# A change to a kernel

A Trainium2 kernel in raw Bass. Each change is traced through the code before it is run; then its result is given, and at the end why.

## The inputs

From the reference program:

~~~python
D_MODEL = 1024
BATCH = 1
SEQ = 256
DEPTH = 2
GRID_W = 64
CTX_LEN = 256
N_Q_HEADS = 8
N_KV_HEADS = 2
HEAD_DIM = 64
ATTN_WIDTH = N_Q_HEADS * HEAD_DIM
KV_WIDTH = N_KV_HEADS * HEAD_DIM
Q_BLOCK = 128
ROPE_THETA = 10000.0
POOL_WINDOWS = (2, 4, 8, 16)
N_POOL_GROUPS = 4
POOL_GROUP_DIM = 128
POOL_WIDTH = N_POOL_GROUPS * POOL_GROUP_DIM
MIX_IN_WIDTH = ATTN_WIDTH + 2 * KV_WIDTH + POOL_WIDTH
MIX_OUT_WIDTH = ATTN_WIDTH + POOL_WIDTH
CONV_WIDTH = D_MODEL
CONV_K = 3
N_EXPERTS = 16
EXPERT_FF = 1024
CAPACITY_FACTOR = 2
NORM_EPS = 1e-6
DEEPNORM_ALPHA = (2 * DEPTH) ** 0.25
DEEPNORM_BETA = (8 * DEPTH) ** -0.25
H_A = 8
NOPE = 64
ROPE_D = 32
V_A = 64
Q_LORA = 256
KV_LORA = 128
W_A = H_A * V_A
H_B = 8
HD_B = 64
W_B = H_B * HD_B
H_C = 8
HD_C = 64
W_C = H_C * HD_C
DECAY_LORA = 64
AAA_LORA = 64
MV_LORA = 32
SHIFT_COLS = 3 * W_C + DECAY_LORA + AAA_LORA
RWKV_DECAY_SCALE = 0.606531
GN_EPS = 64e-5
EPS = 1e-6
NEG_INF = -1e30
IN_COLS = sum(IN_SIZES)
def setup_inputs(seed=0):
    out = dict(first_inputs(seed))
    for name, value in second_inputs(seed + 1).items():
        if name != "x":
            out[name + "_2"] = value
    return out
def setup_inputs(seed=0):
    import zlib
    import numpy as np
    out = dict(_drawn_inputs(seed))
    spreads = {}
    factors = {'ctx': 8.0,
     'c_ctx': 3.175,
     'b_mod': 5.926,
     'q_norm_g': 8.0,
     'k_norm_g': 8.0,
     'pool_scale': 8.0,
     'mla_qa_g_2': 8.0,
     'mla_kva_g_2': 8.0,
     'mla_q_g_2': 8.0,
     'mla_knope_g_2': 8.0,
     'mla_krope_g_2': 8.0,
     'fox_q_g_2': 8.0,
     'fox_k_g_2': 8.0,
     'rwkv_k_k_2': 4.613,
     'rwkv_lnx_g_2': 6.202,
     'rwkv_lnx_b_2': 6.457}
    for name, (base, spread) in spreads.items():
        noise = np.random.default_rng([zlib.crc32(name.encode()), seed]).standard_normal(out[name].shape)
        drawn = base * np.exp(spread * noise) if base else spread * noise
        out[name] = __import__('jax').numpy.asarray(drawn.astype(out[name].dtype))
    for name, factor in factors.items():
        out[name] = (out[name] * factor).astype(out[name].dtype)
    return out
~~~

## The kernel

This version passes the check below. Parts that the changes do not touch are left out, as marked.

~~~python
from contextlib import ExitStack
import numpy as np
import concourse.bass as bass
from concourse import mybir
F32 = mybir.dt.float32
U32 = mybir.dt.uint32
ALU = mybir.AluOpType
ACT = mybir.ActivationFunctionType
AX_X = mybir.AxisListType.X
P = 128
T = 256
TT = T // P
D = 1024
KD = D // P
E = 16
# ... lines 16 to 18 left out
HALF = 512
# ... lines 20 to 26 left out
SLOT = 8 * HALF
# ... lines 28 to 30 left out
LEVELS = 6
H2 = 8
FILL = {"lora": 8, "kk_sum": 12, "rk_sum": 6, "tok": 6, "level": 3, "w1": 4, "gh": 6, "y0": 6, "move1": 5, "move2": 5,
        "read": 5, "gn_mean": 6, "gn_sum": 12}
FILL_POINTS = ["lora", "kk_sum", "rk_sum", "tok"] + ["level"] * (LEVELS - 1) + ["w1", "gh", "y0", "move1", "move2", "read",
# ... lines 36 to 42 left out
def _put(parts, offsets, name, a):
    a = np.asarray(a, np.float32)
    a = a.reshape(a.shape[0], -1)
    full = np.zeros((P, a.shape[1]), np.float32)
    full[:a.shape[0]] = a
    offsets[name] = (sum(x.shape[1] for x in parts), a.shape[1])
    parts.append(full)
def common_tables():
    parts, at = [], {}
    _put(parts, at, "ident", np.eye(P))
    _put(parts, at, "head_ones", np.kron(np.eye(2), np.ones((64, 64))))
    _put(parts, at, "ones", np.ones((P, P)))
    strip = np.arange(P) % 32
    _put(parts, at, "sum_row0", np.repeat((strip == 0)[:, None], P, 1))
    _put(parts, at, "sum_cols", np.stack([strip == 0, strip == 1], 1))
    _put(parts, at, "eps", np.full((P, 1), EPS))
    _put(parts, at, "gn_eps", np.full((P, 1), GN_EPS))
    return np.concatenate(parts, 1), at
def first_tables():
    parts, at = [], {}
# ... lines 63 to 66 left out
    _put(parts, at, "swap", swap)
    inv = np.float32(10000.0) ** (-np.arange(0, 32, 2, dtype=np.float32) / np.float32(32))
    row, col = np.arange(T) // 64, np.arange(T) % 64
    ang = np.concatenate([row[:, None].astype(np.float32) * inv, col[:, None].astype(np.float32) * inv], 1)
    ang = np.tile(np.repeat(ang, 2, 1).T, (2, 1))
    _put(parts, at, "cos", np.cos(ang))
    _put(parts, at, "sin", np.sin(ang))
    band = np.zeros((TT, P, 4, T))
    for g, w in enumerate((2, 4, 8, 16)):
# ... lines 76 to 80 left out
    _put(parts, at, "band", band.transpose(1, 0, 2, 3))
    _put(parts, at, "iota", np.repeat(np.arange(T)[None], P, 0))
    _put(parts, at, "token", np.stack([np.arange(P), np.arange(P) + P], 1))
    _put(parts, at, "own_expert", np.kron(np.eye(E), np.ones((1, CAP))))
    return np.concatenate(parts, 1), at
def second_tables():
    parts, at = [], {}
# ... lines 88 to 91 left out
    _put(parts, at, "swap", swap)
    inv = np.float32(10000.0) ** (-np.arange(0, 32, 2, dtype=np.float32) / np.float32(32))
    ang = (np.arange(T, dtype=np.float32)[:, None] * inv).T
# ... lines 95 to 97 left out
    _put(parts, at, "cos", c)
    _put(parts, at, "sin", s)
    causal = np.where(np.arange(P)[None] <= np.arange(P)[:, None], 0.0, NEG)
    _put(parts, at, "causal", np.concatenate([causal, np.zeros((P, P)), causal], 1))
    i, t = np.arange(P)[:, None] % CH, np.arange(CH)[None]
    _put(parts, at, "upper", np.concatenate([i < t, i <= t], 1))
    _put(parts, at, "neg_pair", -1.0 * ((i // 2 == t // 2) & (i > t)))
    _put(parts, at, "neg_pair_t", -1.0 * ((i // 2 == t // 2) & (i < t)))
    _put(parts, at, "ident64", i == t)
# ... lines 107 to 112 stand in the diff
    _put(parts, at, "right", np.concatenate([-8.0 * (row >= FF + H2), 1.0 * (row // H2 == FF // H2)], 1))
    _put(parts, at, "carry", np.repeat((np.arange(2 * T)[None] % CH != 0), P, 0))
    return np.concatenate(parts, 1), at
def param_columns(inp=None):
    f = (lambda n: inp[n]) if inp is not None else (lambda n: None)
    parts, at = [], {}
    def col(name, a, tiles, rows=P):
        a = np.zeros((tiles, rows), np.float32) if a is None else np.asarray(a).reshape(tiles, rows)
        _put(parts, at, name, a.T)
# ... lines 122 to 128 left out
    two = lambda a: None if a is None else np.tile(a, 2)
# ... lines 130 to 133 left out
    for layer in range(2):
# ... lines 135 to 139 left out
        kn, kr = g("mla_knope_g"), g("mla_krope_g")
        col(f"mk_g{layer}", None if kn is None else np.concatenate([kn, kr]), 1, 96)
# ... lines 142 to 153 left out
    def up(self, *key):
        self.value += 1
        self.marks[key] = self.value
        return self.handle, 1
    def at(self, *key):
        return self.handle, self.marks.get(key, 1)
# ... lines 160 to 174 left out
MOD_BEHIND = (("early", 0, 1), ("early", 1, 2), ("late", 0, 2), ("late", 2, 4), ("late", 4, 6), ("late", 6, 6))
MOD_ORDER = [c for g in MOD_GROUPS.values() for c in g]
MOD_GATES = [c for c in MOD_ORDER if c[1] // 2 in (2, 5)]
def weight_stream(w):
# ... lines 179 to 183 left out
    def modulation(group, first=0, end=None):
        for layer, j in MOD_GROUPS[group][first:end]:
            add(("mod", layer, j), rows(w["w_mod"][layer, :, j * HALF:(j + 1) * HALF]))
    modulation("front")
    for layer in range(2):
        if layer == 0:
            for j, (a, b) in enumerate(((0, 512), (512, 768), (768, 1280))):
# ... lines 191 to 195 left out
            for j in range(2):
                add(("mix_out", 0, j), rows(w["w_mix_out"][0, :, j * HALF:(j + 1) * HALF]))
        else:
            for n, j in enumerate((2, 4, 3, 5, 0, 1)):
                add(("conv_in", j), rows(w["w_conv_in"][0, :, j * HALF:(j + 1) * HALF]))
                modulation(*MOD_BEHIND[n])
            for j in range(2):
                add(("mix_out", 1, j), rows(w["w_conv_out"][0, :, j * HALF:(j + 1) * HALF]))
        for s in range(3 * KD * NG):
            add(("expert", layer, s), None)
    for layer in range(2):
        wi = w["w_in_2"][layer]
        for j in range(3):
            add(("in", layer, "rkv", j), rows(wi[:, SH + j * HALF:SH + (j + 1) * HALF]))
        add(("in", layer, "lora"), rows(wi[:, SH + 3 * HALF:SH + 3 * HALF + P]))
        add(("in", layer, "gate_c"), rows(wi[:, G_C:G_C + HALF]))
        add(("in", layer, "gate_a"), rows(wi[:, G_A:G_A + HALF]))
        add(("in", layer, "gate_b"), rows(wi[:, G_B:G_B + HALF]))
        def merge(b, j):
            a = MG + b * D + j * HALF
            add(("in", layer, "merge", b, j), rows(wi[:, a:a + HALF]))
# ... lines 217 to 220 left out
        add(("in", layer, "fq"), rows(wi[:, F_Q:F_Q + HALF]))
        add(("uq", layer), rows(w["mla_w_uq_2"][layer]))
        add(("in", layer, "fk"), rows(wi[:, F_K:F_K + HALF]))
        add(("ukv", layer), rows(w["mla_w_ukv_2"][layer]))
        add(("in", layer, "fv"), rows(wi[:, F_V:F_V + HALF]))
# ... lines 226 to 230 left out
        for j in range(2):
            add(("out", layer, j), rows(w["w_out_2"][layer][:, j * HALF:(j + 1) * HALF]))
    return order
def two_block_program(nc, w, out, marks, order):
    number = {key: n for n, (key, _) in enumerate(order)}
# ... lines 236 to 240 left out
    for n, (key, _) in enumerate(order):
# ... lines 242 to 249 left out
        before = latest.get(place[n])
# ... lines 251 to 258 left out
    tab_at, first_at, second_at, par_at = (f()[1] for f in (common_tables, first_tables, second_tables, param_columns))
    n_tab, n_first, n_second, n_par = (w[n].shape[1] for n in ("tables", "tables_first", "tables_second", "params"))
    with ExitStack() as ctx:
        def sb(name, cols, dt=F32):
            return ctx.enter_context(nc.sbuf_tensor(name, [P, cols], dt))
        ring = sb("ring", RING * SLOT)
        h_t = sb("h", TT * D)
        h = h_t[:, :].rearrange("p (a d) -> p a d", a=TT)
        ln_t = sb("ln", 2 * D)
        ln = ln_t[:, :].rearrange("p (a d) -> p a d", a=2)
# ... lines 269 to 275 stand in the diff
        ps_t = ctx.enter_context(nc.psum_tensor("ps", [P, 8 * HALF], F32))
        def bank(b, n=HALF):
            return ps_t[:, b * HALF:b * HALF + n]
        def T1(name):
            o, n = tab_at[name]
            return tab[:, o:o + n]
        def T2(name, which=first_at):
            o, n = which[name]
            return tab2[:, o:o + n]
# ... lines 285 to 332 left out
        parts = (small_t[:, 640:1152], sc.take(512))
# ... lines 334 to 347 left out
        ff.update(wk=Scratch().take(256), di=Scratch(1024).take(512, E), dg=Scratch(1536).take(512, E), ut=Scratch(4096).take(2048, KD))
# ... lines 349 to 351 left out
        modcol_t = sb("modcol", 128)
# ... lines 353 to 380 left out
        rw = {}
# ... lines 382 to 385 left out
        rw.update(gb=sg.take(1024, 4, 2), gk=sg.take(1024, 4, 2))
        rw.update(eL=sc.take(512), kr=sc.take(1024, 2, 2, 2))
        b0 = sc.top
        rw.update(bt=sc.take(512, 2), kt=sc.take(512, 2), bh=sc.take(512, 2), kh=sc.take(512, 2), bonus=sc.take(512))
        rw.update(inv=sc.take(1024, 2, 2, 4))
        g0 = sc.top
        rw.update(prod=sc.take(512, 2, 4), lev0=sc.take(512, 4, 2), wk=sc.take(1024, 4, 2), v_tok=sc.take(512, 4, 2),
                  bh_tok=sc.take(512, 4, 2), kh_tok=sc.take(512, 4, 2), y=sc.take(512, 2), z=sc.take(512, 2),
                  odd=sc.take(256, 2, 2), even=sc.take(384, 3, 2), state=sc.take(256, 2, 2))
# ... lines 395 to 400 stand in the diff
        pairs = [(jj, tt) for tt in range(2) for jj in range(2)]
        sc = Scratch(low)
        at2 = dict(oa=oa, ob=gate_t[:, D:2 * D].rearrange("p (j t) -> p j t", j=4), cq=sc.take(512, 2), ckv=sc.take(256),
                   q=sc.take(2048, 8), k=sc.take(2048, 8), v=sc.take(1024, TT), fq=sc.take(1024, 4), fk=sc.take(1024, 4),
                   fv=sc.take(1024, TT), sq=sc.take(1024, 2), sd=sc.take(1024, 2))
        ff_at = sc.top
        at2.update(xn=sc.take(512), t1=sc.take(512), t2=sc.take(512), score=sc.take(768, 2), prob=sc.take(768, 2),
                   prob_t=sc.take(768, 2), stat=sc.take(64), right=sc.take(256))
        at2["left"] = at2["sq"][:, :, 0:T]
# ... lines 410 to 413 left out
        assert n_second + 1024 <= tab2.shape[1]
        def merge_gate(b, i):
# ... lines 416 to 421 left out
            return tab2[:, n_second + i * 2 * T:n_second + (i + 1) * 2 * T].rearrange("p (j t) -> p j t", j=2)
# ... lines 423 to 439 left out
        def woven_by(step):
            return sum((NORM_FILL + ATT_FILL)[:step + 1]) // (2 * KD)
# ... lines 442 to 462 left out
        def unit_source(s):
# ... lines 464 to 467 left out
            o = unit_bank(s) * HALF + (T if s == 2 else 0)
            return ps_t[r0:r1, o:o + n]
# ... lines 470 to 485 left out
        def _(sp):
            n = 0
            while n < len(order):
                key, shape = order[n]
                if key[0] == "expert":
# ... lines 491 to 498 left out
                    continue
                if occupant[n] is not None:
                    sp.wait_ge(used, occupant[n] + 1)
                elif n >= widened:
                    sp.wait_ge(*consumed(("mix_in", 2)))
                    sp.wait_ge(*S("norm_dve").at("out", ("first", 2)))
# ... lines 505 to 509 left out
                if key == ("mix_in", 1):
                    sp.dma_start(tab2[:, 0:n_first], w["tables_first"]).then_inc(loaded("tables_first")[0], 16)
# ... lines 512 to 517 left out
        def _(act):
# ... lines 519 to 526 left out
            def mod_part(l, j):
# ... lines 528 to 530 left out
                A(parts[mod_half((l, j))], bank(mod_bank((l, j))), ACT.Copy).then_inc(*S("mod_act").up("part", l, j))
            def turned(name, dst, a, scale, bias):
                act.wait_ge(*S("turn_pe").at(name, a, 0))
                for k in range(4):
                    src = bank(4 + 2 * a)[:, k * P:(k + 1) * P]
                    if bias is None:
                        A(dst[:, k, a * P:(a + 1) * P], src, ACT.Copy, scale=scale(k)).then_inc(*S("turn_act").up(name, a, k))
# ... lines 538 to 551 left out
            def attention0():
# ... lines 553 to 555 left out
                for w_ in range(10):
# ... lines 557 to 568 left out
                    if 1 <= w_ <= 8:
                        for hh in range(2):
# ... lines 571 to 574 left out
                            A(m0["prob_t"][:, hh], bank((6, 3)[hh]), ACT.Copy).then_inc(*Sa.up("prob_t", 0, v))
# ... lines 576 to 590 left out
            def ffn(l):
# ... lines 592 to 599 left out
                with act.Fori(0, NG) as g:
# ... lines 601 to 605 left out
                    A(ff["hg"], ps_t[:, 0:2 * HALF], ACT.Silu).then_inc(*Sx.up("silu"))
                    for b in range(2):
                        act.wait_ge(*Spx.turn(g, "turned", b))
                        A(ff["ht"][:, 4 * b:4 * b + 4], bank(6 + b).rearrange("p (k n) -> p k n", k=4), ACT.Copy
# ... lines 610 to 623 left out
            def second(l):
# ... lines 625 to 631 left out
                for n in range(4):
# ... lines 633 to 636 left out
                    if n < 3:
                        src = ps_t[:, 2 * n * HALF:(2 * n + 2) * HALF].rearrange("p (j t) -> p j t", j=4)
                        A(s2["raw"][:, n % 2, :, 1:257], src, ACT.Copy).then_inc(*Sa.up("raw", l, n))
                    else:
                        A(s2["raw"][:, 1, 0, 1:257], bank(6, T), ACT.Copy).then_inc(*Sa.up("raw", l, n))
# ... lines 642 to 644 left out
                if l:
                    act.wait_ge(*Sp.at("v_down"))
                    A(s2["vd"][0:32], bank(2, T)[0:32], ACT.Copy).then_inc(*Sa.up("v_down"))
# ... lines 648 to 654 left out
            def recurrence(l, p):
# ... lines 656 to 683 left out
                act.wait_ge(*Sv.at("kk_floor", *K))
                A(rw["tmp"], rw["tmp"], ACT.Ln).then_inc(*Sa.up("kk_log", *K))
                act.wait_ge(*Sa.at("kk_log", *K))
                A(rw["tmp"], rw["tmp"], ACT.Exp, scale=-0.5).then_inc(*Sa.up("kk_rs", *K))
                act.wait_ge(*Sv.at("exponents", *K))
                A(rw["eN"], rw["L"], ACT.Exp, scale=-1.0).then_inc(*Sa.up("eN", *K))
                A(rw["eLm"], rw["eLm"], ACT.Exp).then_inc(*Sa.up("eLm", *K))
                A(rw["eL"], rw["L"], ACT.Exp).then_inc(*Sa.up("eL", *K))
# ... lines 692 to 697 stand in the diff
                      ).then_inc(*Sa.up("tok", *K, i))
                filled(3)
                for n in range(1, LEVELS):
                    for hh in range(2):
                        act.wait_ge(*Sp.at("step", *K, n, hh))
                        A(rw["prod"][:, hh], bank(2 + hh, 256).rearrange("p (r n) -> p r n", r=4), ACT.Copy
                          ).then_inc(*Sa.up("step", *K, n, hh))
                    filled(3 + n)
                act.wait_ge(*Sp.at("w1", *K))
                A(rw["wk"][:, :, :, 0:64], bank(4).rearrange("p (r h n) -> p r h n", r=4, h=2), ACT.Copy).then_inc(*Sa.up("w1", *K))
# ... lines 708 to 710 left out
                for c in range(2):
                    A(rw["y"].rearrange("p j (a c t) -> p c (j a) t", a=2, c=2)[:, c], bank(c, T).rearrange("p (r t) -> p r t", r=4),
                      ACT.Copy).then_inc(*Sa.up("y0", *K, c))
                act.wait_ge(*Sp.at("carried", *K, 0))
                A(rw["even"], bank(5, 384).rearrange("p (x j n) -> p x j n", x=3, j=2), ACT.Copy).then_inc(*Sa.up("even", *K))
                act.wait_ge(*Sp.at("carried", *K, 1))
                A(rw["odd"], bank(4, 256).rearrange("p (x j n) -> p x j n", x=2, j=2), ACT.Copy).then_inc(*Sa.up("odd", *K))
# ... lines 718 to 728 left out
            def attention_parts(l):
# ... lines 730 to 748 left out
                def forget_gate():
                    rows = slice(FF, FF + 2 * H2)
# ... lines 751 to 767 left out
            def woven(l, step):
                for n in range(woven_by(step - 1) if step > 0 else 0, woven_by(step) if step >= 0 else 0):
# ... lines 770 to 774 left out
                    elif key[2] == "fv":
                        A(dst, bank(fill_bank(n)), ACT.Copy).then_inc(*S("weave_act").up(l, n))
                    else:
                        A(dst, bank(fill_bank(n)).rearrange("p (j t) -> p j t", j=2), ACT.Copy).then_inc(*S("weave_act").up(l, n))
            def attention2(l):
# ... lines 780 to 782 left out
                for u in range(17):
# ... lines 784 to 792 left out
                    if u >= 1:
# ... lines 794 to 797 left out
                        A(at2["prob_t"][:, v % 2], bank(4 + v % 2, 384), ACT.Copy).then_inc(*Sa.up("prob_t", 1, l, v))
# ... lines 799 to 802 left out
            act.dma_start(small_t[:, 0:512].rearrange("p (g d) -> p g d", g=4),
                          w["w_pool_grp"].rearrange("p (g d) -> p g d", g=4)).then_inc(loaded("small")[0], 16)
            act.wait_ge(*S("mod_dve").at("columns", 0, 1))
            for i, (n, x) in enumerate((("x_t", "ut"), ("ctx_t", "uc"))):
# ... lines 807 to 811 left out
            for u in range(3):
                norm(("first", u), consumed(("mix_in", 0)) if u == 1 else S("mix_pe").at("qk", u), bank((0, 1, 3)[u]), P, 512, 64, m0)
# ... lines 814 to 816 left out
            for g in range(4):
                act.wait_ge(*S("pool_pe").at("mean", g))
                A(m0["pooled"][:, g], bank(4 + g % 2, T), ACT.Copy).then_inc(*S("pool_act").up("mean", g))
# ... lines 820 to 836 left out
        def _(pe):
            M = nc.tensor.matmul
            def mod_fold(l, j):
                m, half = j // 2, j % 2
# ... lines 841 to 957 left out
            def attention0():
                Sa, Sp, Sv = S("att_act"), S("att_pe"), S("att_dve")
                chunks = MOD_GROUPS["attention"]
                pe.wait_ge(*S("norm_dve").at("out", ("first", 2)))
# ... lines 962 to 1006 left out
            def pool0():
                Sp = S("pool_pe")
                band = T2("band").rearrange("p (a g t) -> p a g t", a=TT, g=4)
                pe.wait_ge(*loaded("small"))
# ... lines 1011 to 1039 left out
            def mixer1():
# ... lines 1041 to 1043 left out
                first = ("conv_in", 2)
                turn("mix1", h, 0, ready)
                turned("mix1", 0)
                pe.wait_ge(*has_landed(first))
# ... lines 1048 to 1050 left out
                by_halves(0, slot(first), ut, 1).then_inc(used, 1)
                mod_fold(*early[0])
                for n, j in enumerate((2, 4, 3, 5, 0, 1)):
# ... lines 1054 to 1072 left out
                    group, first, end = MOD_BEHIND[n]
                    for c in MOD_GROUPS[group][first:end]:
                        mod_fold(*c)
            def ffn(l):
# ... lines 1077 to 1114 left out
                with pe.Fori(0, NG) as g:
# ... lines 1116 to 1141 left out
                    for a in range(TT):
                        for half in range(2):
                            mm = M(bank(2 * a + half), ff["put_g"][:, a * P:(a + 1) * P], ff["ye"][:, half * HALF:(half + 1) * HALF],
# ... lines 1145 to 1147 left out
            def second(l):
                Sa, Sp, Sv = S("second_act"), S("second_pe"), S("second_dve")
                ht = s2["ht"]
                first = ("in", l, "rkv", 0)
                for a in range(TT):
                    turn(f"sec{l}", xn_tok, a, lambda a: Sv.at("normed", l, a))
                    turned(f"sec{l}", a)
                    if a == 0:
                        pe.wait_ge(*has_landed(first))
                    mm = by_halves(0, slot(first), ht, a)
                mm.then_inc(used, 1)
                def tiles(key, banks, lhs0=0, n=4):
                    for i in range(n):
                        mm = project(bank(banks[i // 2])[:, i % 2 * T:i % 2 * T + T],
# ... lines 1162 to 1186 left out
            def fill_tiles(l):
                for n, (key, i, _) in enumerate(fill_jobs(l)):
# ... lines 1189 to 1203 left out
            def weave_tiles(l):
                for n, (key, i, _) in enumerate(weave_jobs(l)):
# ... lines 1206 to 1224 left out
            def recurrence(l, p, lora, ht, filler):
                Sa, Sp, Sv, So = S("rwkv_act"), S("rwkv_pe"), S("rwkv_dve"), S("rwkv_pool")
                K = (l, p)
                halves = [slice(64 * c, 64 * c + 64) for c in range(2)]
# ... lines 1229 to 1243 left out
                pe.wait_ge(*Sa.at("kk_sq", *K))
                M(bank(2), T1("head_ones"), rw["tmp"], start=True, stop=True).then_inc(*Sp.up("kk_sum", *K))
                fill("kk_sum")
                pe.wait_ge(*Sv.at("rk", *K, 1))
                pe.wait_ge(*Sv.at("kk_floor", *K))
                M(bank(3), T1("head_ones"), rw["tmp"], start=True, stop=True).then_inc(*Sp.up("rk_sum", *K))
                fill("rk_sum")
                if l:
# ... lines 1252 to 1270 stand in the diff
                       lambda tt, jj: rw["kr"][:, jj, tt, 0])
                for i in range(4):
                    if i == 1:
                        pe.wait_ge(*So.at("hats", *K, 1))
                    if i >= 2:
                        pe.wait_ge(*Sa.at("tok", *K, i - 2))
                    for r, (jj, tt) in enumerate(pairs):
                        mm = nc.tensor.transpose(bank(4 + i % 2)[:, r * P:(r + 1) * P], src[i](tt, jj), T1("ident"))
                    mm.then_inc(*Sp.up("tok", *K, i))
                    if i == 1:
                        pe.wait_ge(*Sv.at("gb", *K))
                        gram("kt", (0, 1), slice(0, 2)).then_inc(*Sp.up("gram_k", *K))
                fill("tok")
# ... lines 1284 to 1310 stand in the diff
                for r in range(4):
                    for hh in range(2):
                        for rows in halves:
                            q = 2 * r + hh
                            mm = M(bank(4)[rows, q * 64:q * 64 + 64], rw["gk"][rows, r, hh, 0:64], vt[rows, r, hh], start=True, stop=True)
                mm.then_inc(*Sp.up("w1", *K))
                fill("w1")
                pe.wait_ge(*Sa.at("w1", *K))
# ... lines 1319 to 1325 stand in the diff
                for r, (jj, tt) in enumerate(pairs):
                    for hh in range(2):
                        for c, rows in enumerate(halves):
                            cols = slice((2 * jj + tt) * 64, (2 * jj + tt) * 64 + 64)
                            M(bank(c, T)[halves[hh], cols], gh[rows, r, hh, 0:64], rw["gb"][rows, r, hh, 64:P], start=True, stop=False)
                            M(bank(c, T)[halves[hh], cols], vt[rows, r, hh], rw["gk"][rows, r, hh, 64:P], start=False, stop=True)
                for r, (jj, tt) in enumerate(pairs):
                    for hh in range(2):
                        for c, rows in enumerate(halves):
                            cols = slice((2 * jj + tt) * 64, (2 * jj + tt) * 64 + 64)
                            mm = M(bank(2 + c)[halves[hh], cols], gh[rows, r, hh, 64:P], rw["gb"][rows, r, hh, 64:P], start=True, stop=True)
                mm.then_inc(*Sp.up("y0", *K))
                def chunk(c, x, carry):
                    tt, rows = c // 2, halves[c % 2]
                    for r, (jj, tt_) in enumerate(pairs):
                        if tt_ != tt:
                            continue
                        for hh in range(2):
                            o = (2 * x + jj) * 64
                            dst = bank(4 if c % 2 else 5)[halves[hh], o:o + 64]
# ... lines 1346 to 1371 left out
                pe.wait_ge(*Sa.at("even", *K))
                pe.wait_ge(*Sa.at("odd", *K))
                pe.wait_ge(*Sv.at("z", *K))
                state = lambda c, jj, rows: rw["even"][rows, 1, jj] if c == 1 else rw["state"][rows, c - 2, jj]
                for c in range(1, 4):
                    if c > 1:
                        pe.wait_ge(*Sv.at("state", *K, c))
                    if c < 3:
                        for jj in range(2):
                            for rows in halves:
                                pm = rw["odd"][rows, 0, jj] if c == 1 else rw["even"][rows, 0, jj]
# ... lines 1383 to 1385 left out
                    for jj in range(2):
                        for rows in halves:
# ... lines 1388 to 1404 left out
            def attention_parts(l):
# ... lines 1406 to 1439 left out
                def swap2(s):
# ... lines 1441 to 1445 left out
                    M(bank(5, n)[r0:r1], T2("swap", second_at)[r0:r1, r0:r1], at2["xn"][r0:r1, 0:n], start=True, stop=True
# ... lines 1447 to 1494 left out
            def attention2(l, weaver):
                Sa, Sp, Sv = S("att_act"), S("att_pe"), S("att_dve")
                for u in range(18):
                    if u < 16:
# ... lines 1499 to 1508 left out
                        for a in range(TT):
# ... lines 1510 to 1512 left out
                            if u >= 8:
                                if a == 0:
                                    pe.wait_ge(*Sv.at("left", 1, l, u))
# ... lines 1516 to 1557 left out
        def _(ve):
# ... lines 1559 to 1692 left out
            def post_norm(l, part, ready, between):
# ... lines 1694 to 1697 left out
                for a in range(TT):
                    for half in range(2):
# ... lines 1700 to 1702 left out
                        ve.wait_ge(*ready(a, half))
# ... lines 1704 to 1709 left out
                        V.bn_stats(pn["st"][:, a, 6 * half:6 * half + 6], t).then_inc(*Sv.up("stats", *k))
# ... lines 1711 to 1761 left out
            def ffn(l):
                Sa, Sp, Sv = S("ffn_act"), S("ffn_pe"), S("ffn_dve")
                wk, vals, st = ff["wk"][0:E], ff["vals"][0:E], ff["st"]
# ... lines 1765 to 1776 left out
                V.tensor_copy(wk, bank(1, T)[0:E]).then_inc(*Sv.up("wk", l, 0))
                for r in range(4):
                    ve.wait_ge(*Sv.at("wk", l, r))
                    m8 = vals[:, 8 * r:8 * r + 8]
                    V.max(m8, wk).then_inc(*Sv.up("max8", l, r))
                    ve.wait_ge(*Sv.at("max8", l, r))
                    V.max_index(idx_u[0:E, 8 * r:8 * r + 8], m8, wk).then_inc(*Sv.up("index", l, r))
                    if r < 3:
                        ve.wait_ge(*Sv.at("index", l, r))
                        V.match_replace(wk, m8, wk, -1.0).then_inc(*Sv.up("wk", l, r + 1))
# ... lines 1787 to 1804 left out
                with ve.Fori(0, NG) as g:
# ... lines 1806 to 1810 left out
                    V.tensor_scalar(ff["put_g"], T2("iota"), ff["cols_g"][:, 0], ff["cols_g"][:, 1], ALU.is_equal, ALU.mult
# ... lines 1812 to 1814 left out
                    for b in range(2):
                        V.tensor_tensor(ff["hg"][:, b * HALF:(b + 1) * HALF], bank(2 + b), ff["hg"][:, b * HALF:(b + 1) * HALF],
                                        ALU.mult).then_inc(*Sx.up("hidden", b))
                    ve.wait_ge(used, g * (3 * KD) + (base + 3 * KD))
                    V.tensor_copy(ff["ye"], ps_t[:, 4 * HALF:6 * HALF]).then_inc(*Sx.up("ye"))
                    for a in range(TT):
                        ve.wait_ge(*Spx.turn(g, "y", a))
                        V.tensor_tensor(ff["acc"][:, a], ps_t[:, 2 * a * HALF:(2 * a + 2) * HALF], ff["acc"][:, a], ALU.add
# ... lines 1823 to 1830 left out
            def second(l):
# ... lines 1832 to 1839 left out
                for n in range(4):
# ... lines 1841 to 1845 left out
                    V.tensor_tensor(diff, raw[:, :, 0:T], raw[:, :, 1:T + 1], ALU.subtract).then_inc(*Sv.up("diff", l, n))
# ... lines 1847 to 1855 left out
                else:
                    ve.wait_ge(*Sv.at("mixed", l, 3))
                    V.tensor_tensor(s2["diff"], v_first, s2["rkv"][:, 2], ALU.subtract).then_inc(*Sv.up("towards"))
# ... lines 1859 to 1867 left out
            def recurrence(l, p):
# ... lines 1869 to 1871 left out
                half = lambda ap, jj: ap[:, jj * T:jj * T + T]
# ... lines 1873 to 1877 left out
                for jj in range(2):
                    if p == 0:
                        ve.wait_ge(*S("second_act").at("nu", 3) if l else S("second_act").at("raw", l, 3))
                    V.tensor_scalar(half(rw["kk"], jj), half(k, jj), PC(f"k_k{l}", 2 * p + jj), None, ALU.mult
# ... lines 1882 to 1887 left out
                V.tensor_tensor_scan(rw["L"], T2("carry", second_at), rw["lw"], 0.0, ALU.mult, ALU.add).then_inc(*Sv.up("L", *K))
                for jj in range(2):
                    V.tensor_scalar(half(rw["kmod"], jj), half(rw["a"], jj), 1.0, PC(f"k_a{l}", 2 * p + jj), ALU.subtract, ALU.mult
# ... lines 1891 to 1893 left out
                V.tensor_tensor(rw["eLm"], rw["L"], rw["lw"], ALU.subtract).then_inc(*Sv.up("before", *K))
                V.tensor_tensor(rw["eH"].rearrange("p (c t) -> p c t", c=8), chunks[:, :, CH - 1:CH].to_broadcast([P, 8, CH]), chunks,
                                ALU.subtract).then_inc(*Sv.up("exponents", *K))
# ... lines 1897 to 1904 left out
                for jj in range(2):
                    V.scalar_tensor_tensor(out=half(rw["tmp"], jj), in0=half(r, jj), scalar=PC(f"r_k{l}", 2 * p + jj),
                                           in1=half(rw["kmod"], jj), op0=ALU.mult, op1=ALU.mult).then_inc(*Sv.up("rk", *K, jj))
# ... lines 1908 to 1910 left out
                mul(flat(rw["bt"]), rw["a"], rw["eN"], "bt", *K)
                ve.wait_ge(*Sa.at("eLm", *K))
                mul(rw["kr"][:, :, :, 0], by_tile(rw["kk"]), by_tile(rw["eLm"]), "kq", *K)
                ve.wait_ge(*Sa.at("eL", *K))
                mul(rw["kr"][:, :, :, 1], by_tile(r), by_tile(rw["eL"]), "rq", *K)
                mul(flat(rw["kt"]), rw["kmod"], rw["eN"], "kt", *K)
                ve.wait_ge(*Sp.at("rk_sum", *K))
                mul(rw["bonus"], bank(3), v, "bonus", *K)
                upper = T2("upper", second_at).unsqueeze(1).unsqueeze(1).to_broadcast([P, 2, 4, P])
                small = lambda n: T2(n, second_at).unsqueeze(1).unsqueeze(1).to_broadcast([P, 2, 4, 64])
                grams = lambda n: ps_t[:, 0:2 * HALF].rearrange("p (h r n) -> p h r n", h=2, r=4)
                by_head = lambda ap: ap.rearrange("p r h n -> p h r n")
                inv = rw["inv"]
                ve.wait_ge(*So.at("hats", *K, 1))
                ve.wait_ge(*Sp.at("gram_b", *K))
# ... lines 1926 to 1934 stand in the diff
                    V.tensor_tensor(m, m, T2("ident64", second_at).unsqueeze(1).to_broadcast([P, 8, 64]), ALU.add
                                    ).then_inc(*Sv.up("inv", *K, 0, hh))
                ve.wait_ge(*Sp.at("gram_k", *K))
                V.tensor_tensor(by_head(rw["gk"]), grams("k"), upper, ALU.mult).then_inc(*Sv.up("gk", *K))
# ... lines 1939 to 1947 stand in the diff
                    V.tensor_scalar(gh[:, hh], bank(2 + hh).rearrange("p (r n) -> p r n", r=4), -1.0, None, ALU.mult
                                    ).then_inc(*Sv.up("gh", *K, hh))
                ve.wait_ge(*Sp.at("y0", *K))
                V.tensor_tensor(rw["z"].rearrange("p j (a c t) -> p c (j a) t", a=2, c=2),
                                ps_t[:, 2 * HALF:4 * HALF].rearrange("p (c x r t) -> p c x r t", c=2, x=2, r=4)[:, :, 0],
                                rw["kr"][:, :, :, 1].rearrange("p j a (c t) -> p c (j a) t", c=2), ALU.add).then_inc(*Sv.up("z", *K))
                stt, even, odd = rw["state"], rw["even"], rw["odd"]
                for c in (1, 2):
                    ve.wait_ge(*(Sv.at("state", *K, c) if c > 1 else Sa.at("odd", *K)))
                    for jj in range(2):
                        x = jj * T + c * CH + CH - 1
                        prior, carried = (even[:, 1, jj], odd[:, 1, jj]) if c == 1 else (stt[:, 0, jj], even[:, 2, jj])
# ... lines 1960 to 1978 left out
                for jj in range(2):
                    V.tensor_scalar(half(yf, jj), half(yf, jj), PC(f"lnx_g{l}", 2 * p + jj), PC(f"lnx_b{l}", 2 * p + jj),
# ... lines 1981 to 1988 left out
            def attention_parts(l):
                Sa, Sp, Sv = S("second_act"), S("second_pe"), S("second_dve")
                Nd = S("norm_dve")
                def norm2(s):
# ... lines 1993 to 2006 left out
                    elif s in ROPED:
# ... lines 2008 to 2013 left out
                        wide = lambda name: T2(name, second_at)[r0:r1].unsqueeze(1).to_broadcast([r1 - r0, tiles, T])
# ... lines 2015 to 2030 left out
                def forget_gate():
                    V.memset(at2["right"], 0.0).then_inc(*Sv.up("zero", l))
                    rows = slice(FF, FF + 2 * H2)
# ... lines 2034 to 2038 left out
                    V.tensor_tensor(f[:, 2], f[:, 1], f[:, 0], ALU.subtract).then_inc(*Sv.up("log_f", l))
                    ve.wait_ge(*Sv.at("log_f", l))
                    V.tensor_tensor_scan(f[:, 3], T1("ones")[rows, 0:1].to_broadcast([2 * H2, T]), f[:, 2], 0.0, ALU.mult, ALU.add
# ... lines 2042 to 2044 left out
                    right = T2("right", second_at)[rows]
                    V.tensor_scalar(at2["right"][rows], f[:, 3], right[:, 0:1], right[:, 1:2], ALU.mult, ALU.add).then_inc(*Sv.up("right", l))
# ... lines 2047 to 2055 left out
                for x, b in enumerate(BRANCHES):
# ... lines 2057 to 2077 left out
            def attention2(l):
# ... lines 2079 to 2082 left out
                def left(u):
                    ve.wait_ge(*Sv.at("left_zero", l, u % 2))
                    V.tensor_scalar(at2["left"][rows, u % 2], at2["ff"][rows, 3], T2("with_cum", second_at)[rows, u - 8:u - 7],
                                    T2("with_one", second_at)[rows, u - 8:u - 7], ALU.mult, ALU.add).then_inc(*Sv.up("left", *K, u))
                for i in range(2):
                    V.memset(at2["left"][:, i], 0.0).then_inc(*Sv.up("left_zero", l, i))
                for u in (8, 9):
                    left(u)
                for u in range(18):
                    if u < 16:
# ... lines 2093 to 2097 left out
                        V.scalar_tensor_tensor(out=sc_, in0=bank(u % 2, 384), scalar=96.0 ** -0.5 if u < 8 else 0.125,
                                               in1=T2("causal", second_at), op0=ALU.mult, op1=ALU.add).then_inc(*Sv.up("score", *K, u))
# ... lines 2100 to 2104 left out
                        if 8 <= u < 14:
                            left(u + 2)
# ... lines 2107 to 2128 left out
            for i, (n, x) in enumerate((("x_t", "ut"), ("ctx_t", "uc"))):
# ... lines 2130 to 2136 left out
            mixed = lambda l: lambda a, half: consumed(("mix_out", l, half)) if a else S("mix_pe").at("out", l, half)
            summed = lambda l: lambda a, half: S(f"expert{l}_dve").turn(NG - 1, "acc", a)
# ... lines 2139 to 2156 left out
        def _(po):
            G = nc.gpsimd
            def gate_bias(l, i):
                m = (2, 5)[i]
                if l:
                    po.wait_ge(*S("post_dve").at("weighed", 0, i, 1, 1))
                po.dma_start(gate[:, i], w["b_mod"][l:l + 1, m * D:(m + 1) * D].to_broadcast([P, D])
                             ).then_inc(loaded(f"gate_bias{i}")[0], 16)
            def ln_params(l, part, last):
                if last is not None:
                    po.wait_ge(*last)
                for i, n in enumerate(("ln_mix_g", "ln_mix_b") if part == 0 else ("ln_ffn_g", "ln_ffn_b")):
                    po.dma_start(ln[:, i], w[n][l:l + 1, :].to_broadcast([P, D])).then_inc(loaded("ln")[0], 16)
            def router(l):
                if l:
                    po.wait_ge(*S("ffn_pe").at("logits", 0))
                po.dma_start(small_t[:, 512:640], w["w_router"][l]).then_inc(loaded("router")[0], 16)
            def ffn(l):
                Sx = S(f"expert{l}_pool")
                base = number[("expert", l, 0)]
                po.wait_ge(*S("ffn_dve").at("pick", l, 1))
                Sx.open_loop()
                with po.Fori(0, NG) as g:
                    po.wait_ge(used, g * (3 * KD) + (base - KD))
                    G.tensor_copy(ff["pick_g"], ff["pick"][:, :, bass.ds(g * P, P)]).then_inc(*Sx.up("pick"))
                    po.wait_ge(*S("ffn_dve").at("cols", l))
                    po.wait_ge(used, g * (3 * KD) + (base + 1))
                    G.tensor_copy(ff["cols_g"], ff["cols"][:, :, bass.ds(g, 1)]).then_inc(*Sx.up("cols"))
                Sx.close_loop(NG)
            def second(l):
                Sv, So = S("second_dve"), S("second_pool")
                if l == 0:
                    po.wait_ge(*S("expert1_dve").turn(NG - 1, "put"))
                    po.dma_start(tab2[:, 0:n_second], w["tables_second"]).then_inc(loaded("tables_second")[0], 16)
                    po.wait_ge(*S("ffn_pe").at("logits", 1))
                else:
                    po.wait_ge(*S("rwkv_pe").at("lora", 0, 1))
                for dst, src in ((small_t[:, 0:512], w["rwkv_lora"][l]),
                                 (small_t[:, 512:640], w["rwkv_v_down_2"]),
                                 (small_t[0:32, 640:1152], w["rwkv_v_up_2"][0])):
                    po.dma_start(dst, src).then_inc(loaded("small2")[0], 16)
                for p in range(2):
                    K = (l, p)
                    Ra, Rp, Rv, Ro = S("rwkv_act"), S("rwkv_pe"), S("rwkv_dve"), S("rwkv_pool")
                    flat = lambda ap: ap.rearrange("p j t -> p (j t)")
                    po.wait_ge(*Ra.at("eH", *K))
                    po.wait_ge(*Rv.at("b", *K))
                    G.tensor_tensor(flat(rw["bh"]), rw["a"], rw["eH"], ALU.mult).then_inc(*Ro.up("hats", *K, 0))
                    G.tensor_tensor(flat(rw["kh"]), rw["kmod"], rw["eH"], ALU.mult).then_inc(*Ro.up("hats", *K, 1))
                    for n in range(1, LEVELS):
# ... lines 2207 to 2217 stand in the diff
            gate_bias(0, 1)
            po.wait_ge(*consumed(("mod", 0, 7)))
            ln_params(0, 0, None)
            router(0)
            gate_bias(1, 0)
            ffn(0)
            ln_params(0, 1, S("post_dve").at("h", 0, 0, 1))
            gate_bias(1, 1)
# ... lines 2226 to 2231 left out
def host_arrays(inp):
# ... lines 2233 to 2250 left out
    for m, name in enumerate(("w_exp_gate", "w_exp_up", "w_exp_down")):
# ... lines 2252 to 2268 left out
~~~

## The check

Each version is built for the chip and then run in the instruction-level simulator with its race detector on. The run must end, and the outputs must be finite and agree with the reference within bounds. A version can fail by a data race, a semaphore race, a deadlock, NaN or inf, wrong values, a read of memory that it has not written, or a refusal by the build. The simulator fills memory that was never written with NaN and refuses most reads of bytes that still belong to an earlier tile.

## Change 1, to the kernel above

~~~diff
--- before.py
+++ after.py
@@ -107,6 +107,7 @@
     for n in range(1, LEVELS):
         b = 2 ** n
         _put(parts, at, f"level{n}", (i // (2 * b) == t // (2 * b)) & (i // b + 1 == t // b))
+        _put(parts, at, f"level_t{n}", (i // (2 * b) == t // (2 * b)) & (t // b + 1 == i // b))
     row = np.arange(P)[:, None]
     _put(parts, at, "with_cum", 8.0 * (row == FF + np.arange(H2)[None]))
     _put(parts, at, "with_one", 1.0 * (row == FF + H2 + np.arange(H2)[None]))
@@ -269,7 +270,7 @@
         gate_t = sb("gate", 2 * D)
         gate = gate_t[:, :].rearrange("p (a d) -> p a d", a=2)
         tab = sb("tab", n_tab)
-        tab2 = sb("tab2", max(n_first, n_second))
+        tab2 = sb("tab2", max(n_first, n_second + 1024))
         par = sb("par", n_par)
         small_t = sb("small", 1152)
         arena = sb("arena", ARENA)
@@ -395,6 +396,7 @@
         rw["gh"] = Scratch(g0).take(1024, 4, 2)
         rw["lev1"] = Scratch(b0).take(512, 4, 2)
         rw["tmp2"] = rw["lw"]
+        rw["ga"] = rw["even"].rearrange("p x j n -> p (x j) n")[:, 0:4]
         assert sc.top <= 21760, sc.top
         keep = Scratch(21760)
         oa, gates_kept = keep.take(1024, 4), keep.take(2048, KD)
@@ -692,6 +694,8 @@
                 A(rw["eH"], rw["eH"], ACT.Exp).then_inc(*Sa.up("eH", *K))
                 for point in range(3):
                     filled(point)
+                act.wait_ge(*Sv.at("inv0", *K))
+                A(rw["ga"], bank(3)[:, T:2 * T].rearrange("p (r n) -> p r n", r=4), ACT.Copy).then_inc(*Sa.up("ga", *K))
                 for i, (n, c) in enumerate((("v_tok", 0), ("bh_tok", 0), ("kh_tok", 0), ("wk", 64))):
                     act.wait_ge(*Sp.at("tok", *K, i))
                     A(rw[n][:, :, :, c:c + 64], bank(4 + i % 2).rearrange("p (r h c) -> p r h c", r=4, h=2), ACT.Copy
@@ -1252,19 +1256,23 @@
                     pe.wait_ge(*S("second_dve").at("blend", 1))
                 pe.wait_ge(*Sv.at("kt", *K))
                 pe.wait_ge(*Sa.at("a", *K, 1))
-                def gram(x, banks, which, back=False):
+                def gram(x, banks, which):
                     for r, (jj, tt) in enumerate(pairs):
                         for hh in range(2):
                             for c in range(2):
                                 rows, tok = halves[hh], slice(tt * P + 64 * c, tt * P + 64 * c + 64)
                                 kr = rw["kr"][rows, jj, tt, which, 64 * c:64 * c + 64]
-                                left, right = (kr, rw[x][rows, jj, tok]) if back else (rw[x][rows, jj, tok], kr)
-                                n = 64 if back else P
-                                mm = M(bank(banks[hh])[halves[c], r * n:(r + 1) * n], left, right, start=True, stop=True)
+                                mm = M(bank(banks[hh])[halves[c], r * P:(r + 1) * P], rw[x][rows, jj, tok], kr, start=True, stop=True)
                     return mm
                 gram("bt", (0, 1), slice(0, 2)).then_inc(*Sp.up("gram_b", *K))
                 pe.wait_ge(*Sv.at("bonus", *K))
-                gram("bt", (2, 3), 0, back=True).then_inc(*Sp.up("gram_a", *K))
+                for r, (jj, tt) in enumerate(pairs):
+                    for hh, half, o in ((0, 0, 0), (1, 1, 0), (1, 0, T)):
+                        for c in range(2):
+                            rows, tok = halves[hh], slice(tt * P + 64 * c, tt * P + 64 * c + 64)
+                            mm = M(bank(2 + hh)[halves[(c + half) % 2], o + r * 64:o + r * 64 + 64],
+                                   rw["kr"][rows, jj, tt, 0, 64 * c:64 * c + 64], rw["bt"][rows, jj, tok], start=True, stop=True)
+                mm.then_inc(*Sp.up("gram_a", *K))
                 src = (lambda tt, jj: s2["rkv"][:, 2, 2 * p + jj, tt * P:(tt + 1) * P],
                        lambda tt, jj: rw["bh"][:, jj, tt * P:(tt + 1) * P],
                        lambda tt, jj: rw["kh"][:, jj, tt * P:(tt + 1) * P],
@@ -1284,27 +1292,50 @@
                 inv, prod, wk, gh = rw["inv"], rw["prod"], rw["wk"], rw["gh"]
                 def blocks(hh):
                     return [(r, rows) for r in range(4) for rows in halves]
+                def step(n, hh, r, c):
+                    rows = halves[c]
+                    return M(bank(2 + hh)[halves[(c + hh) % 2], r * 64:r * 64 + 64], rw[f"lev{n % 2}"][rows, r, hh], inv[rows, hh, 0, r],
+                             start=True, stop=True)
+                def forward(hh, r, c):
+                    rows = halves[c]
+                    return M(bank(hh)[halves[(c + hh) % 2], r * 64:r * 64 + 64], inv[rows, hh, 1, r], prod[rows, hh, r],
+                             start=True, stop=True)
+                def transposed(hh, r, c):
+                    rows = halves[c]
+                    return M(bank(hh)[rows, 256 + r * 64:256 + r * 64 + 64], prod[rows, hh, r], inv[rows, hh, 1, r],
+                             start=True, stop=True)
+                each = [(r, c) for r in range(4) for c in range(2)]
                 for n in range(1, LEVELS):
                     pe.wait_ge(*So.at("level", *K, n))
                     for hh in range(2):
                         pe.wait_ge(*Sv.at("inv", *K, n - 1, hh))
-                        for r, rows in blocks(hh):
-                            mm = M(bank(2 + hh)[rows, r * 64:r * 64 + 64], rw[f"lev{n % 2}"][rows, r, hh], inv[rows, hh, 0, r],
-                                   start=True, stop=True)
-                        mm.then_inc(*Sp.up("step", *K, n, hh))
+                    for r in range(4):
+                        for hh in range(2):
+                            for c in range(2):
+                                mm = step(n, hh, r, c)
+                            if r == 3:
+                                mm.then_inc(*Sp.up("step", *K, n, hh))
                     if n == 1:
                         pe.wait_ge(*Sv.at("gk", *K))
-                    for hh in range(2):
-                        pe.wait_ge(*Sa.at("step", *K, n, hh))
-                        for x in range(2):
-                            if x == 0 and n == LEVELS - 1:
-                                continue
-                            for r, rows in blocks(hh):
-                                left, right = (inv[rows, hh, 1, r], prod[rows, hh, r])
-                                if x:
-                                    left, right = right, left
-                                mm = M(bank(hh)[rows, x * 256 + r * 64:x * 256 + r * 64 + 64], left, right, start=True, stop=True)
-                        mm.then_inc(*Sp.up("inv", *K, n, hh))
+                    pe.wait_ge(*Sa.at("step", *K, n, 0))
+                    for r, c in each:
+                        mm = transposed(0, r, c)
+                    pe.wait_ge(*Sa.at("step", *K, n, 1))
+                    if n == LEVELS - 1:
+                        mm.then_inc(*Sp.up("inv", *K, n, 0))
+                        for r, c in each:
+                            mm = forward(1, r, c)
+                        mm.then_inc(*Sp.up("inv", *K, n, 1))
+                    else:
+                        for r in range(4):
+                            for hh in range(2):
+                                for c in range(2):
+                                    mm = forward(hh, r, c)
+                                if (r, hh) == (3, 0):
+                                    mm.then_inc(*Sp.up("inv", *K, n, 0))
+                        for r, c in each:
+                            mm = transposed(1, r, c)
+                        mm.then_inc(*Sp.up("inv", *K, n, 1))
                     fill("level")
                 vt, bht, kht = rw["v_tok"], rw["bh_tok"], rw["kh_tok"]
                 pe.wait_ge(*Sa.at("tok", *K, 3))
@@ -1319,7 +1350,7 @@
                 for hh in range(2):
                     pe.wait_ge(*Sv.at("inv", *K, LEVELS - 1, hh))
                     for r, rows in blocks(hh):
-                        mm = M(bank(2 + hh)[rows, r * P:(r + 1) * P], inv[rows, hh, 1, r], wk[rows, r, hh], start=True, stop=True)
+                        mm = M(bank(2 + hh)[rows, r * P:(r + 1) * P], inv[rows, hh, 1 - hh, r], wk[rows, r, hh], start=True, stop=True)
                     mm.then_inc(*Sp.up("gh", *K, hh))
                 fill("gh")
                 pe.wait_ge(*Sv.at("gh", *K, 1))
@@ -1926,9 +1957,10 @@
                 V.tensor_tensor(by_head(rw["gb"]), grams("b"), upper, ALU.mult).then_inc(*Sv.up("gb", *K))
                 ve.wait_ge(*Sp.at("gram_a", *K))
                 back = ps_t[:, 2 * HALF:4 * HALF].rearrange("p (h x n) -> p h x n", h=2, x=2)[:, :, 0].rearrange("p h (r n) -> p h r n", r=4)
-                V.tensor_tensor(inv[:, :, 0], back, small("neg_pair"), ALU.mult).then_inc(*Sv.up("inv0", *K))
+                inv4 = inv.rearrange("p h x r n -> p (h x) r n")
+                V.tensor_tensor(inv4[:, 0:4:3], back, small("neg_pair"), ALU.mult).then_inc(*Sv.up("inv0", *K))
                 ve.wait_ge(*Sv.at("gb", *K))
-                V.tensor_tensor(inv[:, :, 1], by_head(rw["gb"])[:, :, :, 0:64], small("neg_pair_t"), ALU.mult).then_inc(*Sv.up("inv_t0", *K))
+                V.tensor_tensor(inv4[:, 1:3], by_head(rw["gb"])[:, :, :, 0:64], small("neg_pair_t"), ALU.mult).then_inc(*Sv.up("inv_t0", *K))
                 ve.wait_ge(*Sv.at("inv_t0", *K))
                 for hh in range(2):
                     m = inv[:, hh].rearrange("p x r n -> p (x r) n")
@@ -1939,9 +1971,9 @@
                 for n in range(1, LEVELS):
                     for hh in range(2):
                         ve.wait_ge(*Sp.at("inv", *K, n, hh))
-                        x = 1 if n == LEVELS - 1 else 0
-                        m = inv[:, hh, x:].rearrange("p x r n -> p (x r n)")
-                        V.tensor_tensor(m, m, bank(hh)[:, x * 256:], ALU.subtract).then_inc(*Sv.up("inv", *K, n, hh))
+                        first, end = (1 - hh, 2 - hh) if n == LEVELS - 1 else (0, 2)
+                        m = inv[:, hh, first:end].rearrange("p x r n -> p (x r n)")
+                        V.tensor_tensor(m, m, bank(hh)[:, first * 256:end * 256], ALU.subtract).then_inc(*Sv.up("inv", *K, n, hh))
                 gh = by_head(rw["gh"])
                 for hh in range(2):
                     ve.wait_ge(*Sp.at("gh", *K, hh))
@@ -2207,11 +2239,13 @@
                         if n == 1:
                             po.wait_ge(*Rv.at("gb", *K))
                             po.wait_ge(*Rp.at("gram_k", *K))
+                            po.wait_ge(*Ra.at("ga", *K))
                         if n >= 3:
                             po.wait_ge(*Rp.at("step", *K, n - 2, 1))
-                        G.tensor_tensor(rw[f"lev{n % 2}"].rearrange("p r h n -> p (r h) n"),
-                                        rw["gb"].rearrange("p r h n -> p (r h) n")[:, :, 0:64],
-                                        T2(f"level{n}", second_at).unsqueeze(1).to_broadcast([P, 8, 64]), ALU.mult
+                        level = lambda name: T2(f"{name}{n}", second_at).unsqueeze(1).to_broadcast([P, 4, 64])
+                        G.tensor_tensor(rw[f"lev{n % 2}"][:, :, 0], rw["gb"][:, :, 0, 0:64], level("level"), ALU.mult
+                                        ).then_inc(*Ro.up("level", *K, n, 0))
+                        G.tensor_tensor(rw[f"lev{n % 2}"][:, :, 1], rw["ga"], level("level_t"), ALU.mult
                                         ).then_inc(*Ro.up("level", *K, n))
             po.wait_ge(*consumed(("mod", 0, 3)))
             gate_bias(0, 0)
~~~

### Trace

1. The hunks, in order.
 - Tables: five `level_t{n}` masks, 64 columns each.
 - `tab2` width becomes `max(n_first, n_second + 1024)`.
 - `rw["ga"]` aliases the first four 64-column blocks of `even`.
 - ACT copies bank 3, columns 256–511, into `ga` after `inv0`.
 - PE: `gram` loses `back`; a new `gram_a` loop writes banks 2 and 3.
 - PE: the level loop becomes `step`, `forward` and `transposed`, with head 1 written to the opposite half.
 - PE: `gh` reads `inv[rows, hh, 1 - hh, r]`.
 - DVE: `inv0` and `inv_t0` go to slots (0,3) and (1,2); the update ranges change.
 - Pool: each level is two multiplies, and the first level also waits on `ga`.

2. Tables. In `level_t1` (b=2), row i=2, column t=0 gives `0//2+1 == 2//2`, true, inside one block of 4. It is the mirror of `level1`. From the printed widths, `n_first` is about 128+256+256+2048+256+2+512 = 3458. `n_second` goes from about 2162 to 2482, so `tab2` is about 3506 wide. That adds roughly 48 columns, or 192 bytes a partition. The assertion `n_second + 1024 <= tab2.shape[1]` holds by construction. RING and ARENA are left out, so no total can be formed.

3. Does the new `gram_a` put each product where the reader expects it? Head 0 writes chunk c to half c of bank 2, columns 0–255. Tuple `(1, 1, 0)` writes head 1's chunk c to half 1-c of bank 3, columns 0–255. `(1, 0, T)` writes it unswapped to columns 256–511. `back` takes x=0 of each bank, and `ga` takes bank 3 from T. All eight (r, c) blocks of each are written before the single increment on the last `mm`, so every read byte is covered. Bank 2 receives only row tile 0 and bank 3 only row tile 64.

4. Is the slot algebra right? `inv4[:, 0:4:3]` is (head 0, x0) and (head 1, x1); `inv4[:, 1:3]` is (head 0, x1) and (head 1, x0). So head 1 holds X transposed, unswapped, in x0, and X with its halves swapped in x1.
 - `step` for head 1 forms lev^T · inv[x0] with lev from `ga`, i.e. A^T X^T. Chunk c lands in half 1-c.
 - `forward(1)`: rows c hold chunk 1-c of both X and prod, giving X^T A^T X^T in half 1-c. That is unswapped, columns 0–255, slot x0.
 - `transposed(1)`: prod^T · X = X A X in rows c, swapped, columns 256–511, slot x1.
 Both updates match their slots. At n=5 head 0 updates columns 256–511 and head 1 columns 0–255. `gh` then uses x1 for head 0 and x0 for head 1, both X transposed and unswapped. The values are right.

5. Is `ga` safe in `even`? The write waits on `Sv.at("inv0", *K)`, which follows `gram_a`. On PE that follows the earlier recurrence's reads, and its waits on `state` 2 and 3 cover DVE's reads of `even`. The later `even` write waits on `carried`, which descends from `inv` 5, `step` 5 and Pool's `level` 5. Pool's reads wait on `Ra.at("ga", *K)`. Any alias made in the omitted scratch lines is not visible.

6. Could the ACT wait on `inv0` close a cycle? `inv0` needs `gram_a`, which needs `bonus`; DVE also needs `hats` and the exponentials. Those ACT instructions precede the new wait, and PE's three fills precede the grams. The `tok` transposes come after `gram_a`. No cycle appears among the printed waits.

7. Bank 3 is read by ACT for `ga` and overwritten by `step` 1. PE waits on `level` 1, which waits on `ga`, and `inv0` finished before `ga`. Pool's semaphore moves twice per level, and PE waits on the second mark, so both halves of `lev` are complete. For n≥3 the overwrite waits on `step` n-2 of head 1, attached to that step's last matmul. These orders hold.

8. Increments in the level loop. At n=1, `step` for head 0 is marked at r=3, before head 1's last pair, and ACT reads bank 2 while PE finishes bank 3. `inv` of head 0 is marked after `forward(0,3,1)`, by which point all `transposed(0)` matmuls were issued. The Trainium skill's TensorE page states that matmuls complete in program order, so DVE may read bank 0 and rewrite `inv[:, 0]`. At n=5 the increment is attached to the `mm` of `transposed(0)`, also sound.

9. Which row tile writes which bank and quadrant? Does any pair of unseparated matmuls share one bank and quadrant from different row tiles?
 - `step`, head 0: row tile 0 to partitions 0–63 of bank 2, row tile 64 to 64–127. Head 1: crossed, in bank 3. Each quadrant has a single source.
 - Bank 0: `transposed(0)` and `forward(0)` both go straight, c to c. A single source again.
 - Bank 1: `forward(1, 3, 1)` reads rows 64–127 and writes `bank(1)[halves[0], 192:256]`. The next PE instruction is `transposed(1, 0, 0)`, which reads rows 0–63 and writes `bank(1)[halves[0], 256:320]`.
 The second pair shares bank 1, partitions 0–63, from row tiles 64 and 0. Between them stand only `for r, c in each:` and the call; `if (r, hh) == (3, 0)` marks head 0 only. No wait separates them.

10. Is queue order enough there? The Trainium skill's PSUM page says different row tiles may not access one PSUM bank at the same time, that software must synchronise them, and that such pairs in one bank and quadrant raised the collision error; it also reports silently wrong sums. Disjoint columns do not help, since the bank is a RAM per partition. The TensorE page has matmuls of distinct tiles overlap, starts about 4 ns apart. In-order completion therefore does not separate the accesses. The next matmul, `transposed(1, 0, 1)`, repeats the clash on partitions 64–127 against `forward(1, 3, 0)`.

11. Did the removed code have this? There head 1 wrote `bank(hh)[rows, ...]` from the same `rows` for both x, so each quadrant had one row tile. The kept `y0` code similarly gives `bank(c, T)` to row tile c alone. The mix is new, and it occurs at n=1 through 4; n=5 runs only `forward(1)` and escapes.

12. Weighing: placement, masks, signs, slots and cross-engine waits all close. What remains is bank 1, where two row tiles write one quadrant back to back at levels 1–4 with nothing between them. It lies on every schedule of the printed code, first at level 1 of the first recurrence. The forecast is a PSUM bank conflict. The uncertainty is whether the simulator's detector enforces the row-tile rule between two PE writes; if it does not, the values come out right.

Verdict before the run: it fails with a data race (chance of passing: 45 in 100).

### Result

The version failed with a data race.

~~~text
PsumBankConflict: PSUM bank conflict (core 0): PE WRITE(ps) and the earlier PE WRITE(ps) both use PSUM bank 1, partitions 0-31, and nothing orders them: the earlier instruction is PE instruction #2910 and engine PE is only synchronized with PE instructions through #2886. PSUM collision: two Tensor Engine matmuls from different row tiles (stationary operands at SBUF partitions 64 and 0, tiling mode 64x64) write the same PSUM bank quadrant (partitions 0-63 and 0-63) without ordering. The PE array runs different row tiles of one tiling mode concurrently; on trn2 this is NRT error 1004 (PSUM_COLLISION) at 4 or more fp32 columns per matmul and silently wrong sums at 1-2 columns.
Prior Instruction I-3799 :  PE Matmult out=[dt.float32@ps_set+704:[[4096, 64], [1, 64]]] in=[dt.float32@arena_set+1605824:[[24832, 64], [1, 64]], dt.float32@arena_set+1605312:[[24832, 64], [1, 64]]] start_tensor_calc=True stop_tensor_calc=True tile_size=(64, 64) tile_position=(64, 0) 
Current Instruction I-3800 :  PE Matmult out=[dt.float32@ps_set+768:[[4096, 64], [1, 64]]] in=[dt.float32@arena_set+15872:[[24832, 64], [1, 64]], dt.float32@arena_set+16384:[[24832, 64], [1, 64]]] start_tensor_calc=True stop_tensor_calc=True tile_size=(64, 64) tile_position=(0, 0) 
~~~

## Trying a fix

Step 9 found this pair. The message's prior write at `ps_set+704` is `forward(1, 3, 1)`, stationary at partition 64; the current one at `+768` is `transposed(1, 0, 0)`, stationary at partition 0. PE must wait for the completion of the last `forward(1, ...)` before `transposed(1, ...)` starts.

~~~diff
--- before.py
+++ after.py
@@ -1334,4 +1334,6 @@
                                 if (r, hh) == (3, 0):
                                     mm.then_inc(*Sp.up("inv", *K, n, 0))
+                        mm.then_inc(*Sp.up("forward", *K, n))
+                        pe.wait_ge(*Sp.at("forward", *K, n))
                         for r, c in each:
                             mm = transposed(1, r, c)
~~~

The new increment sits on `forward(1, 3, 1)`, so the wait covers both row tiles before bank 1 changes its mapping. The next level's `forward(1)` already follows a wait on DVE's `inv`. Sixteen increments are added on `rwkv_pe`, in PE order and under a new key, so earlier marks stay covered and PE waits only on work already issued. The remaining risk is a fault later in the run, such as the left-out uses of `even`. Chance of passing: 88 in 100.

The patched version passed the check.

The run bears out the cause: with the `forward` wait in place the check passes, and no second fault showed; the patched version was not run on a chip. The patch cures the fault, because head 1's `forward` matmuls now complete before head 1's `transposed` ones start. It gives up their overlap at levels 1 to 4, for pairs in different quadrants too. The change is otherwise kept whole, and the printed lines show no other place to mend.

## Why change 1 failed

The rule that decides it stands in the message and on the Trainium skill's PSUM page alike: two TensorE matmuls from different row tiles of one tiling mode may not write one bank and quadrant unordered. Before the change, both products of head 1 went from `rows` to the same `rows`, so each quadrant of its bank had one source row tile and needed no wait.

A chip would be harmed: the PSUM page reports this pairing, measured on trn2, as error 1004 at 4 or more fp32 columns, and these matmuls write 64.

The trace in hindsight. Step 9 decided it, and step 10 gave the right rule. Step 1's summary is too wide: "with head 1 written to the opposite half" holds for `step` and `forward`, but `transposed` writes head 1 to the same `rows`, as steps 4 and 9 go on to use.

Step 12's doubt, whether the detector enforces the row-tile rule between two PE writes, is settled: it does. That the first clash falls at level 1 of the first recurrence is likely, since the message names no level. The second clash of step 10, `transposed(1, 0, 1)` against `forward(1, 3, 0)`, was not reported separately; the one wait of the patched version orders it too. Step 2's space total and step 5's possible aliases of `even` rested on left-out lines; the patched version passed the check with both as they are.

To carry over. When a change crosses the output half of some tiled matmuls, list for every PSUM bank and quadrant which stationary row tile writes it, and look for matmuls from two row tiles with no wait for completion between them, even at disjoint columns.
